# A change to a kernel

A Trainium2 kernel in raw Bass. Each change is traced through the code before it is run; then its result is given, and at the end why.

## The inputs

From the reference program:

~~~python
D_MODEL = 1024
BATCH = 1
SEQ = 256
DEPTH = 2
D_MIX = D_MODEL
D_MLSTM = D_MIX // 2
D_SB = D_MIX - D_MLSTM
H_MLSTM = 4
DH_MLSTM = D_MLSTM // H_MLSTM
H_SB = 8
DH_SB = D_SB // H_SB
CONV_K = 4
MLSTM_CHUNK = 64
SB_BLOCK = 128
P_IN = 4 * D_MLSTM + 2 * H_MLSTM + 3 * D_SB
D_FF_DENSE = 2752
N_EXPERTS = 8
TOP_K = 2
D_FF_EXPERT = 3584
N_DENSE_LAYERS = (DEPTH + 1) // 2
N_MOE_LAYERS = DEPTH // 2
EPS = 1e-6
M_INIT = -1e30
kernel_name = 'hybrid_mlstm_stickbreak_moe'
_drawn_inputs = setup_inputs
def setup_inputs(seed: int = 0) -> dict:
    key = jax.random.key(seed)
    ks = jax.random.split(key, 20)
    f32 = jnp.float32
    nrm = lambda k, shape, fan_in: jax.random.normal(k, shape, f32) * (fan_in ** -0.5)
    return {
        'x': jax.random.normal(ks[0], (BATCH, SEQ, D_MODEL), f32),
        'norm_mix_g': 1.0 + 0.02 * jax.random.normal(ks[1], (DEPTH, D_MODEL), f32),
        'w_in': nrm(ks[2], (DEPTH, D_MODEL, P_IN), D_MODEL),
        'b_igate': 0.1 * jax.random.normal(ks[3], (DEPTH, H_MLSTM), f32),
        'b_fgate': 3.0 + 3.0 * jax.random.uniform(ks[4], (DEPTH, H_MLSTM), f32),
        'conv_w': nrm(ks[5], (DEPTH, CONV_K, 2 * D_MLSTM), CONV_K),
        'conv_b': 0.02 * jax.random.normal(ks[6], (DEPTH, 2 * D_MLSTM), f32),
        'g_mlstm': 1.0 + 0.02 * jax.random.normal(ks[7], (DEPTH, D_MLSTM), f32),
        'g_sb': 1.0 + 0.02 * jax.random.normal(ks[8], (DEPTH, D_SB), f32),
        'w_out': nrm(ks[9], (DEPTH, D_MIX, D_MODEL), D_MIX),
        'norm_ffn_g': 1.0 + 0.02 * jax.random.normal(ks[10], (DEPTH, D_MODEL), f32),
        'ffn_w_gate': nrm(ks[11], (N_DENSE_LAYERS, D_MODEL, D_FF_DENSE), D_MODEL),
        'ffn_w_up': nrm(ks[12], (N_DENSE_LAYERS, D_MODEL, D_FF_DENSE), D_MODEL),
        'ffn_w_down': nrm(ks[13], (N_DENSE_LAYERS, D_FF_DENSE, D_MODEL), D_FF_DENSE),
        'w_router': nrm(ks[14], (N_MOE_LAYERS, D_MODEL, N_EXPERTS), D_MODEL),
        'moe_w_gate': nrm(ks[15], (N_MOE_LAYERS, N_EXPERTS, D_MODEL, D_FF_EXPERT), D_MODEL),
        'moe_w_up': nrm(ks[16], (N_MOE_LAYERS, N_EXPERTS, D_MODEL, D_FF_EXPERT), D_MODEL),
        'moe_w_down': nrm(ks[17], (N_MOE_LAYERS, N_EXPERTS, D_FF_EXPERT, D_MODEL), D_FF_EXPERT),
        'norm_final_g': 1.0 + 0.02 * jax.random.normal(ks[18], (D_MODEL,), f32),
    }
def setup_inputs(seed=0):
    import zlib
    import numpy as np
    out = dict(_drawn_inputs(seed))
    spreads = {}
    factors = {'b_igate': 38.205,
     'conv_b': 3.439,
     'g_mlstm': 2.902,
     'norm_final_g': 8.381,
     'g_sb': 3.972,
     'norm_ffn_g': 3.289}
    for name, (base, spread) in spreads.items():
        noise = np.random.default_rng([zlib.crc32(name.encode()), seed]).standard_normal(out[name].shape)
        drawn = base * np.exp(spread * noise) if base else spread * noise
        out[name] = __import__('jax').numpy.asarray(drawn.astype(out[name].dtype))
    for name, factor in factors.items():
        out[name] = (out[name] * factor).astype(out[name].dtype)
    return out
~~~

## The kernel

This version passes the check below. Parts that the changes do not touch are left out, as marked.

~~~python
from contextlib import ExitStack
import concourse.bass as bass
from concourse import mybir
F32 = mybir.dt.float32
F32R = mybir.dt.float32r
BF16 = mybir.dt.bfloat16
I32 = mybir.dt.int32
ALU = mybir.AluOpType
ACT = mybir.ActivationFunctionType
AX = mybir.AxisListType
P = 128
TT = 2
D = 1024
KC = D // P
DEPTH = 2
HM, DHM = 4, 128
HS, DHS = 8, 64
CONV_K = 4
DM = HM * DHM
GATES = 4 * DM
SBC = GATES + 2 * HM
FG = HM * KC
# ... lines 23 to 25 left out
FB = 512
NEG = -1e30
EPS = 1e-6
NRAW = 6
NSPLIT = 3
PIECE = 2048
QS, KS, VS, QM, KM, VM, OM = range(7)
BLOCKS = 7
FIRST_COLUMN = [SBC, SBC + 512, SBC + 1024, 0, DM, 2 * DM, 3 * DM]
OUT_PIECES = (2, 3, 0, 1)
MIX_PIECES = 2 * BLOCKS + 4
DENSE_FULL = F_DENSE // FB
TAIL = F_DENSE - DENSE_FULL * FB
FFN_PIECES = 6 * DENSE_FULL + 3
EB = F_EXPERT // FB
JOB_PIECES = 6 * EB
MIX_BASE = [0, MIX_PIECES + FFN_PIECES]
FFN_BASE = MIX_PIECES
MOE_BASE = 2 * MIX_PIECES + FFN_PIECES
# ... lines 45 to 51 stand in the diff
def down_piece(f, half, blocks):
    return 8 + 6 * f + half if f < blocks - 1 else 6 * blocks - 2 + half
class Loop:
    def __init__(self):
        self.reg, self.per = None, {}
    def at(self, kind, value):
        return value if self.reg is None else self.reg * self.per[kind] + value
# ... lines 59 to 65 stand in the diff
    with ExitStack() as ctx:
        def sb(name, shape, dt=F32):
            return ctx.enter_context(nc.sbuf_tensor(name, shape, dt))
        def sem(name):
            return ctx.enter_context(nc.semaphore(name))
        raw = sb("raw", [P, NRAW, PIECE])
        whi = sb("whi", [P, NSPLIT, PIECE], F32R)
        wlo = sb("wlo", [P, NSPLIT, PIECE], F32R)
# ... lines 74 to 76 left out
        xT_hi = sb("xT_hi", [P, KC, TT * P], F32R)
        xT_lo = sb("xT_lo", [P, KC, TT * P], F32R)
# ... lines 79 to 86 left out
        more = sb("more", [P, 1664])
# ... lines 88 to 94 left out
        ident = sb("ident", [P, P])
# ... lines 96 to 110 left out
        convp = sb("convp", [P, KC, DEPTH * (CONV_K + 1)])
        wif = sb("wif", [P, DEPTH, 64])
        wif_hi = sb("wif_hi", [P, DEPTH, 64], F32R)
# ... lines 114 to 116 left out
        gT = sb("gT", [P, 2 * DEPTH, KC])
# ... lines 118 to 136 left out
        ps = ctx.enter_context(nc.psum_tensor("ps", [P, 8, 512], F32))
        qkp = scratch[:, 0:2080].rearrange("p (c t) -> p c t", c=8)
# ... lines 139 to 145 stand in the diff
        decay = pT = shift
        squares = more[:, P:P + 1024].rearrange("p (a t) -> p a t", a=2)
        unused = [v.rearrange("p (t d) -> p t d", t=TT) for v in
                  (scratch[:, 1536:1792], scratch[:, 1792:2048], more[:, 1152:1408], more[:, 1408:])]
        silu = scratch[:, 0:1024]
        prod = scratch[:, 1024:2048]
        slots = more[:, 0:TT * P].rearrange("p (a t) -> p a t", a=2)
# ... lines 153 to 155 left out
        diag = more[:, 1152:1152 + TT * P].rearrange("p (t n) -> p t n", t=TT)
        xT_f = qkc
        def later_keys(part, a):
            step = 768 * part + 384 * a + 256 + P
# ... lines 160 to 173 left out
        arrived = [sem(f"arrived{i}") for i in range(NRAW)]
        hi_ready = sem("hi_ready")
        lo_ready = sem("lo_ready")
        piece_used = sem("piece_used")
        x_in = [sem("x_in0"), sem("x_in1")]
# ... lines 179 to 187 stand in the diff
        hT_ready = sem("hT_ready")
        diag_ready = sem("diag_ready")
# ... lines 190 to 197 left out
        eps_ready = sem("eps_ready")
        consts = sem("consts")
# ... lines 200 to 207 stand in the diff
        h_ready = sem("h_ready")
        ssq_ready = sem("ssq_ready")
# ... lines 210 to 297 left out
        MIX_SEAM, FFN_SEAM, ROUTE_SEAM = (0, 2), 1, 3
        PER_JOB = {"piece": JOB_PIECES, "block": EB, "job": 1, "tile": TT, "half": 2, "stored": 16,
                   "part": 2 * TT}
        @block.sync
        def _(sp):
            loop = Loop()
            def load(i, parts):
                if loop.reg is not None or i >= NRAW:
                    sp.wait_ge(lo_ready, loop.at("piece", i - NRAW + 1))
                for place, src in parts:
                    sp.dma_start(place, src).then_inc(arrived[i % NRAW], 16)
            def cols(i, w, half, c0, n=FB):
                v = raw[:, i % NRAW, :].rearrange("p (k n) -> p k n", k=4)
                rows_ = w[half * 512:(half + 1) * 512, bass.ds(c0, n)]
                load(i, [(v, rows_.rearrange("(k p) n -> p k n", p=P))])
            def two_rows(i, w, r0):
                v = raw[:, i % NRAW, :].rearrange("p (k n) -> p k n", k=2)
                load(i, [(v, w[bass.ds(r0, 256), :].rearrange("(k p) n -> p k n", p=P))])
            def mixer(l):
# ... lines 317 to 334 stand in the diff
            for half in range(2):
                cols(n + half, wg, half, 0)
            for half in range(2):
                cols(n + 2 + half, wu, half, 0)
            with sp.Fori(0, DENSE_FULL - 1) as r:
                loop.reg, loop.per = r, {"piece": 6}
                for half in range(2):
                    cols(n + 4 + half, wg, half, (r + 1) * FB)
                for half in range(2):
                    cols(n + 6 + half, wu, half, (r + 1) * FB)
                for half in range(2):
                    two_rows(n + 8 + half, wd, r * FB + 256 * half)
            loop.reg = None
            n += 6 * DENSE_FULL - 2
            c0 = DENSE_FULL * FB
            for w in (wg, wu):
                v = raw[:, n % NRAW, 0:KC * TAIL].rearrange("p (k n) -> p k n", k=KC)
# ... lines 352 to 359 left out
            def job(e, next_rows=False):
# ... lines 361 to 363 left out
                for f in range(EB):
# ... lines 365 to 371 left out
                    if f == 3 and next_rows:
                        sp.wait_ge(x_sent, 16 * 2 * TT)
                        sp.wait_ge(xg_ps, loop.at("half", 2))
# ... lines 375 to 384 left out
            sp.wait_ge(table_ready, 1)
# ... lines 386 to 392 left out
            for t in range(TT):
                for c in range(2):
                    if c == 0:
                        sp.wait_ge(y_first, t + 1)
                    else:
                        sp.wait_ge(y_ready, Y_FINAL + t + 1)
                    cs = slice(512 * c, 512 * c + 512)
                    sp.dma_start(out[0, t * P:(t + 1) * P, cs], y[:, t, cs]).then_inc(stored, 16)
            sp.wait_ge(stored, 16 * 2 * TT)
        @block.gpsimd
        def _(pool):
# ... lines 404 to 411 left out
            pool.affine_select(out=ident[:], in_=ident[:], compare_op=ALU.not_equal, fill=1.0, base=0,
                               pattern=[[-1, P]], channel_multiplier=1).then_inc(ident_ready, 1)
# ... lines 414 to 441 left out
            pool.wait_ge(spare_ready, 1)
# ... lines 443 to 452 stand in the diff
            pool.dma_start(wr[:], w_router[0].rearrange("(k p) e -> p k e", p=P)).then_inc(small_in, 16)
# ... lines 454 to 545 left out
            of, names, back, part = (extra[:, i] for i in range(4))
            for r in range(EXTRA):
# ... lines 548 to 552 left out
                for t in range(TT):
                    table_op(pool.tensor_tensor(part, job_pos[:, t, 0:E], of, ALU.mult))
                    table_op(pool.tensor_tensor(part, part, back, ALU.add))
                    sum_of(job_pos[:, t, E + r:E + r + 1], part)
                    table_op(pool.tensor_tensor(part, job_w[:, t, 0:E], of, ALU.mult))
                    sum_of(job_w[:, t, E + r:E + r + 1], part)
# ... lines 559 to 562 left out
            for t in range(TT):
                for c in range(2):
                    pool.indirect_dma_start(
                        picked[t][c], None, o_by_slot,
# ... lines 567 to 573 stand in the diff
            done = [0]
            steps = [0]
# ... lines 576 to 579 left out
            def split(i):
                act.wait_ge(arrived[i % NRAW], arrival(i, loop))
                if loop.reg is not None or i >= NSPLIT:
                    act.wait_ge(piece_used, loop.at("piece", i - NSPLIT + 1))
                act.activation(whi[:, i % NSPLIT, :], raw[:, i % NRAW, :], ACT.Copy
                               ).then_inc(hi_ready, 1)
            def split_upto(i):
                while done[0] <= i:
                    split(done[0])
                    done[0] += 1
            def tables(name):
                act.preload_act_table_set(name)
            def square(u, m):
                c, t = m // TT, m % TT
                n = 3 * TT * u
                if u == 0:
                    act.wait_ge(x_in[t], 16)
                elif u < 4:
                    act.wait_ge(h_ready, 4 * (u - 1) + m + 1)
                elif m < 2 * TT - 1:
                    act.wait_ge(part_done[m], jobs)
                else:
                    act.wait_ge(job_done, jobs + 1)
                cs = slice(512 * c, 512 * c + 512)
                act.activation(y[:, t, cs], h[:, t, cs], ACT.Square, scale=D ** -0.5,
                               accum_out=ssq[:, 2 * t + c:2 * t + c + 1]).then_inc(ssq_ready, 1)
                if c == 0:
                    act.wait_ge(ssq_ready, n + 2 * t + 1)
                    act.activation(ssq_eps[:, t:t + 1], ssq[:, 2 * t:2 * t + 1], ACT.Identity,
                                   bias=eps[:]).then_inc(ssq_ready, 1)
            def root(u, t):
                act.wait_ge(ssq_ready, 3 * TT * u + 2 * TT + t + 1)
# ... lines 612 to 618 stand in the diff
                        act.wait_ge(piece_used, MIX_BASE[0] + MIX_PIECES)
                    act.activation(to[:, k, :], turned(s, half, c), ACT.Copy,
                                   scale=gT[:, s, k:k + 1]).then_inc(hT_hi_ready, 1)
            def rb_copy(s):
                act.wait_ge(rb_ps, s + 1)
                act.activation(rb[:], ps[:, 5, 0:256], ACT.Copy).then_inc(rb_ready, 1)
            def xT_copy_half(q, half, bank):
                for t in range(TT):
                    act.wait_ge(xT_ps, 2 * q + t + 1)
                    act.activation(xT_hi[:, 4 * half:4 * half + 4, t * P:(t + 1) * P],
                                   ps[:, bank + t, :].rearrange("p (c t) -> p c t", t=P), ACT.Copy
                                   ).then_inc(xT_hi_ready, 1)
            def seam(s):
                square(s, 0)
                square(s, 1)
                hT_copy(s, 0, xT_hi)
                square(s, 2)
                root(s, 0)
                square(s, 3)
                root(s, 1)
                hT_copy(s, 1, xT_hi)
# ... lines 640 to 664 stand in the diff
                split_upto(n + 2)
                def evacuate(b):
                    act.wait_ge(piece_used, n + 2 * b + 2)
                    bank = ps[:, 2 * (b % 2):2 * (b % 2) + 2, :]
                    if b == VM:
                        act.wait_ge(vm_ones, 1)
                    if b == VS and l == 0:
                        act.wait_ge(zero_rows, 16 * (E - 1))
                    act.wait_ge(rstd_ready, s + 1)
                    for t in range(TT):
                        if b == VM:
                            ins = act.activation(vm[:, t, :, 0:DHM],
                                                 bank[:, t, :].rearrange("p (h d) -> p h d", h=HM),
                                                 ACT.Copy, scale=rstd[:, t:t + 1])
                        else:
                            ins = act.activation((om if b == OM else vs)[:, t, :], bank[:, t, :],
                                                 ACT.Copy, scale=rstd[:, t:t + 1])
                        if t == 0:
                            ins.then_inc(act_step, 1)
                            steps[0] += 1
                    ins.then_inc(rows_out, 1)
# ... lines 686 to 690 left out
                def gate_columns():
                    act.wait_ge(gcol_ps, l + 1)
                    v = ps[:, 6, 64:80].rearrange("p (m t h) -> p m t h", m=2, t=TT)
                    act.activation(acol[:], v[:, 0], ACT.Copy).then_inc(gcol, 1)
                    act.activation(emcol[:], v[:, 1], ACT.Exp, scale=-1.0).then_inc(gcol, 1)
# ... lines 696 to 713 left out
                def soft(p):
# ... lines 715 to 718 left out
                    act.activation(zt[:], zt[:], ACT.Exp, scale=-1.0).then_inc(act_step, 1)
# ... lines 720 to 722 left out
                    if p < 3:
                        act.wait_ge(softp_ready, 4 * l + p + 1)
                        act.activation(soft_hi, softp[:], ACT.Copy).then_inc(soft_hi_ready, 1)
# ... lines 726 to 729 left out
                def pair_rows(p):
                    act.wait_ge(av_ps, 4 * l + p + 1)
                    c = 512 + p * P
                    act.activation(y[:, :, c:c + P], ps[:, 7, 0:256].rearrange(
                        "p (t d) -> p t d", t=TT), ACT.Copy).then_inc(av_out, 1)
# ... lines 735 to 750 stand in the diff
                        if i == 5:
                            gate_columns()
# ... lines 753 to 775 left out
                split_upto(n + 2 * BLOCKS + 2)
# ... lines 777 to 783 left out
                act.activation(msc[:, 3, :], msc[:, 2, :], ACT.Sqrt, scale=1.0 / DHM, bias=eps[:]
                               ).then_inc(mrms, 1)
                split_upto(n + 2 * BLOCKS + 3)
                xT_copy_half(q + 1, 0, 0)
                split_upto(n + 2 * BLOCKS + 4)
# ... lines 789 to 794 stand in the diff
            seam(FFN_SEAM)
            split_upto(FFN_BASE + 2)
# ... lines 797 to 800 left out
            def hid_high_dense(f, width=1024):
                act.wait_ge(prod_ready, loop.at("block", f + 1))
                act.activation(hid_hi[:, f % 2, 0:width], prod[:, 0:width], ACT.Copy
                               ).then_inc(hid_hi_ready, 1)
            n = FFN_BASE
            for i in range(4):
                if i == 1:
                    rb_copy(FFN_SEAM)
                split_upto(n + i + 3)
# ... lines 810 to 846 left out
            def gathered(o):
                for half in range(2):
                    act.wait_ge(xg_ps, loop.at("half", 2 * o + half + 1))
                    act.activation(xT_hi[:, 4 * half:4 * half + 4, 0:P],
                                   ps[:, 2 + half, :].rearrange("p (c t) -> p c t", t=P),
                                   ACT.Copy).then_inc(xg_hi_ready, 1)
            def scatter_matrix():
                act.wait_ge(scatT_ps, loop.at("job", 2 - E))
                act.activation(scatT[:], ps[:, 6, 0:256].rearrange("p (t c) -> p t c", t=TT),
                               ACT.Copy).then_inc(scatT_ready, 1)
# ... lines 857 to 901 left out
            def start_of_job(first=False):
                if first:
                    for k in range(KC):
                        if k % 2 == 0:
                            act.wait_ge((xg_first, xg_ps)[k // 2 % 2], k // 4 + 1)
                        act.activation(xT_hi[:, k, 0:P], first_rows(k), ACT.Copy,
                                       scale=gT[:, ROUTE_SEAM, k:k + 1]).then_inc(xg_first_hi, 1)
# ... lines 909 to 939 left out
        def _(dve):
            loop = Loop()
            done = [0]
# ... lines 943 to 947 left out
            def both(step):
# ... lines 949 to 952 left out
            def split(i):
                dve.wait_ge(hi_ready, loop.at("piece", i + 1))
                dve.tensor_tensor(wlo[:, i % NSPLIT, :], raw[:, i % NRAW, :],
                                  whi[:, i % NSPLIT, :].bitcast(F32), ALU.subtract).then_inc(lo_ready, 1)
            def split_upto(i):
                while done[0] <= i:
                    split(done[0])
                    done[0] += 1
# ... lines 961 to 976 left out
            def token_diagonal(s):
                reciprocals(s)
                for t in range(TT):
                    dve.tensor_scalar(diag[:, t, :], ident[:], rstd[:, t:t + 1], None, ALU.mult
                                      ).then_inc(diag_ready, 1)
            def hT_rest(s, half):
                for c in range(4):
                    k = 4 * half + c
                    if c % 2 == 0:
                        dve.wait_ge(hT_hi_ready, 8 * s + k + 2)
                    dve.scalar_tensor_tensor(xT_lo[:, k, :], turned(s, half, c), gT[:, s, k:k + 1],
                                             xT_hi[:, k, :].bitcast(F32), ALU.mult, ALU.subtract
                                             ).then_inc(hT_ready, 1)
            def seam(s, used, first_piece):
                add_rows(used, s)
                split_upto(first_piece + 1)
                hT_rest(s, 1)
                token_diagonal(s)
                split_upto(first_piece + 2)
            def xT_rest_half(q, half, bank):
                for t in range(TT):
                    dve.wait_ge(xT_hi_ready, 2 * q + t + 1)
                    v = slice(4 * half, 4 * half + 4), slice(t * P, (t + 1) * P)
                    dve.tensor_tensor(xT_lo[:, v[0], v[1]],
                                      ps[:, bank + t, :].rearrange("p (c t) -> p c t", t=P),
                                      xT_hi[:, v[0], v[1]].bitcast(F32), ALU.subtract
                                      ).then_inc(xT_ready, 1)
            def mixer(l):
                n, q, s = MIX_BASE[l], 2 * l, MIX_SEAM[l]
                if l:
                    dve.wait_ge(hid_ready, DENSE_FULL + 1)
# ... lines 1008 to 1033 stand in the diff
                    dve.wait_ge(piece_used, n + 2 * b + 2)
                    dve.wait_ge(rb_ready, s + 1)
                    bank = ps[:, 2 * (b % 2):2 * (b % 2) + 2, :].rearrange(
                        "p b (c t) -> p (b c) t", t=256)
                    if b == QS:
                        ins = dve.scalar_tensor_tensor(qsT[:], bank, DHS ** -0.5, token_scale(4),
                                                       ALU.mult, ALU.mult)
                    else:
                        g = b - QM
                        to = ksT[:] if b == KS else qkp[:, 4 * g:4 * g + 4, 3:259]
                        ins = dve.tensor_tensor(to, bank, token_scale(4), ALU.mult)
                    ins.then_inc(cols_out, 1)
                def convolve(g, part):
                    dve.wait_ge(cols_out, 4 * l + g + 3)
                    for tap in range(CONV_K):
# ... lines 1049 to 1066 left out
                def gate_inputs():
                    dve.wait_ge(grow_ps, l + 1)
                    dve.wait_ge(small_in, SMALL)
# ... lines 1070 to 1125 left out
                        dve.tensor_tensor(y[:, t, 512:], y[:, t, 512:], g[:, 512:], ALU.mult
                                          ).then_inc(y_ready, 1)
# ... lines 1128 to 1134 stand in the diff
                        if i == 2:
                            gate_inputs()
# ... lines 1137 to 1143 stand in the diff
                        if i % 2 == 0 and 4 <= i <= 10:
                            soft(i // 2 - 2)
                        if i in (8, 10):
                            split_upto(n + i + 3)
# ... lines 1148 to 1155 left out
                split_upto(n + 2 * BLOCKS + 2)
# ... lines 1157 to 1183 left out
            def add_rows(used, s):
                for m in range(4):
# ... lines 1186 to 1192 left out
                    part = h[:, t, 512 * c:512 * c + 512]
                    dve.tensor_tensor(part, part, ps[:, 4 + 2 * t + c, :], ALU.add).then_inc(h_ready, 1)
# ... lines 1195 to 1305 left out
            def add_job():
                dve.wait_ge(job_done, loop.at("job", 1))
                dve.wait_ge(picked_added, 4)
                for c in range(2):
                    for t in range(TT):
                        m = TT * c + t
                        dve.wait_ge(scat_ps, loop.at("part", m + 5 - 4 * E))
# ... lines 1313 to 1413 left out
        def _(pe):
            loop = Loop()
            def passes(acc, x_hi, x_lo, w_hi, w_lo, start, stop, weights_move):
                for m, (a, b) in enumerate(((x_hi, w_hi), (x_lo, w_hi), (x_hi, w_lo))):
                    lhs, rhs = (a, b) if weights_move else (b, a)
                    ins = pe.matmul(acc, lhs, rhs, start=start and m == 0, stop=stop and m == 2,
                                    skip_group_check=True)
                return ins
            def piece(i, k):
                pe.wait_ge(lo_ready, loop.at("piece", i + 1))
                return (whi[:, i % NSPLIT, :].rearrange("p (k n) -> p k n", k=k),
                        wlo[:, i % NSPLIT, :].rearrange("p (k n) -> p k n", k=k))
            def keep_busy(n, bank):
                for _ in range(n):
                    pe.matmul(ps[:, bank, 0:P], zero_b[:], zero_b[:], start=True, stop=True,
                              skip_group_check=True)
            def transpose_y(tiles, half, t, bank):
                pe.wait_ge(y_ready, tiles + t + 1)
                for c in range(4):
                    c0 = 512 * half + c * P
                    ins = pe.transpose(ps[:, bank + t, c * P:(c + 1) * P], y[:, t, c0:c0 + P],
# ... lines 1435 to 1444 stand in the diff
                    c0 = 512 * half + c * P
                    ins = pe.transpose(turned(s, half, c)[:, t * P:(t + 1) * P], h[:, t, c0:c0 + P],
# ... lines 1447 to 1469 stand in the diff
            def token_scales(s):
# ... lines 1471 to 1502 left out
            def columns_out(i, half, bank, between=None):
                hi, lo = piece(i, 4)
                for c in range(4):
                    acc = ps[:, bank + c // 2, 256 * (c % 2):256 * (c % 2) + 256]
                    for k in range(4):
                        kk = 4 * half + k
# ... lines 1509 to 1515 left out
            def tokens_out(i, half, bank, between=None):
                hi, lo = piece(i, 4)
                for t in range(TT):
                    s = slice(t * P, (t + 1) * P)
                    for k in range(4):
                        kk = 4 * half + k
# ... lines 1522 to 1527 left out
            def two_rows_out(i, hi_of, lo_of, first, last, chunks=(0, 1), tiles=(0, 1), seam=None):
                hi, lo = piece(i, 2)
                order = [(t, c) for t in tiles for c in range(2)]
                if last:
                    order = [(t, c) for c in range(2) for t in tiles]
                for m, (t, c) in enumerate(order):
                    s = slice(c * 512, (c + 1) * 512)
                    for kk in chunks:
                        ins = passes(ps[:, 4 + 2 * t + c, :], hi_of(kk, t), lo_of(kk, t),
                                     hi[:, kk, s], lo[:, kk, s], start=first and kk == 0,
                                     stop=last and kk == 1, weights_move=True)
# ... lines 1539 to 1541 left out
                        transpose_h(seam, 0, m - 1)
                if 1 in chunks and 1 in tiles:
# ... lines 1544 to 1553 stand in the diff
                    pe.wait_ge(wif_ready, 1)
                    for k in range(KC):
                        w = slice(HM * k, HM * k + FG + HM)
                        ins = passes(ps[0:FG + HM, 7, 0:256], xT_hi[:, k, :], xT_lo[:, k, :],
# ... lines 1558 to 1569 stand in the diff
                        for t in range(TT):
                            c = 64 + 8 * m + 4 * t
                            ins = pe.transpose(ps[:, 6, c:c + HM], rows[r][:, t * P:(t + 1) * P],
                                               ident[0:HM, 0:HM])
# ... lines 1574 to 1586 left out
                def head_values(hd):
# ... lines 1588 to 1592 left out
                    acc = ps[:, HEAD_BANK[hd], :]
# ... lines 1594 to 1630 left out
                for b in range(BLOCKS):
# ... lines 1632 to 1635 left out
                    elif b == KM:
# ... lines 1637 to 1639 left out
                    for half in range(2):
                        i = 2 * b + half
                        out_of = tokens_out if b in (VS, VM, OM) else columns_out
                        if b == 0:
                            first_columns_out(n + i, half, s)
# ... lines 1645 to 1655 stand in the diff
                            pair_values(i // 2 - 3)
                        if i % 2 == 0 and 4 <= i <= 10:
# ... lines 1658 to 1663 left out
                def out_rows(i, chunks=(0, 1), tiles=(0, 1)):
                    c0 = 2 * OUT_PIECES[i]
                    two_rows_out(n + 2 * BLOCKS + i,
                                 lambda kk, t: xT_hi[:, c0 + kk, t * P:(t + 1) * P],
                                 lambda kk, t: xT_lo[:, c0 + kk, t * P:(t + 1) * P],
# ... lines 1669 to 1690 left out
            pe.wait_ge(ident_ready, 1)
# ... lines 1692 to 1708 left out
            def down(i, f):
                pe.wait_ge(hid_ready, loop.at("block", f + 1))
                for half in range(2):
                    def part(v):
# ... lines 1713 to 1728 left out
            for m in range(2):
                pe.wait_ge((scaled, up_scaled)[m], DENSE_FULL)
                pe.wait_ge(lo_ready, n + 1)
                hi = whi[:, n % NSPLIT, 0:KC * TAIL].rearrange("p (k n) -> p k n", k=KC)
                lo = wlo[:, n % NSPLIT, 0:KC * TAIL].rearrange("p (k n) -> p k n", k=KC)
# ... lines 1734 to 1744 left out
            hi, lo = piece(n, 2)
            hv = [v[:, DENSE_FULL % 2, 0:512].rearrange("p (k t) -> p k t", k=2)
                  for v in (hid_hi, hid_lo)]
            for m in range(4):
# ... lines 1749 to 1751 left out
                for kk, k0 in ((0, 0), (1, 64)):
                    ins = passes(ps[:, 4 + 2 * t + c, :], hv[0][k0:, kk, ts], hv[1][k0:, kk, ts],
                                 hi[k0:, kk, cs], lo[k0:, kk, cs], start=False, stop=kk == 1,
                                 weights_move=True)
# ... lines 1756 to 1762 left out
            for half in range(2):
# ... lines 1764 to 1766 left out
                for k in range(4 * half, 4 * half + 4):
                    pe.wait_ge(hT_hi_ready, 8 * s + k + 1)
# ... lines 1769 to 1786 left out
            def gather(o, first=False):
# ... lines 1788 to 1791 left out
                for c in range(KC):
# ... lines 1793 to 1795 left out
                    to = first_rows(c) if first else ps[:, 2 + c // 4, P * (c % 4):P * (c % 4) + P]
# ... lines 1797 to 1807 left out
            def product(i, bank, gathering=None):
                for half in range(2):
                    if gathering is not None:
                        pe.wait_ge(xg_ready, loop.at("half", 2 * gathering + half + 1))
                    hi, lo = piece(n + i + half, 4)
                    for k in range(4):
                        kk = 4 * half + k
# ... lines 1815 to 1826 left out
            def down_piece_job(f, half):
                hi, lo = piece(n + down_piece(f, half, EB), 2)
                last = f == EB - 1 and half == 1
                order = [(kk, c) for kk in range(2) for c in range(2)]
                if last:
                    order = [(kk, c) for c in range(2) for kk in range(2)]
# ... lines 1833 to 1901 left out
def arrival(i, loop):
    last = FFN_BASE + FFN_PIECES - 1
    more = 16 if i >= last and (i - last) % NRAW == 0 else 0
    n = 16 * (i // NRAW + 1) + more
    return n if loop.reg is None else loop.reg * (16 * (loop.per["piece"] // NRAW)) + n
_INS = ['x', 'w_in', 'b_igate', 'b_fgate', 'conv_w', 'conv_b', 'g_mlstm', 'g_sb',
        'w_out', 'norm_ffn_g', 'ffn_w_gate', 'ffn_w_up', 'ffn_w_down', 'w_router', 'moe_w_gate',
        'moe_w_up', 'moe_w_down', 'norm_final_g']
def kernel(**inputs):
    import numpy as np
# ... lines 1912 to 1914 left out
    arrays, args = {}, []
    for name in _INS:
        a = np.ascontiguousarray(inputs[name])
        arrays[f"in_{name}_dram"] = a
        args.append(nc.dram_tensor(f"in_{name}_dram", a.shape, mybir.dt.from_np(a.dtype),
                                   kind="ExternalInput").ap())
    w = inputs["w_in"][:, :, GATES:SBC].reshape(DEPTH, KC, P, 2, HM).transpose(2, 0, 3, 1, 4)
    arrays["w_gates_dram"] = np.ascontiguousarray(w.reshape(P, DEPTH * 2 * FG))
    args.append(nc.dram_tensor("w_gates_dram", (P, DEPTH * 2 * FG), F32, kind="ExternalInput").ap())
# ... lines 1924 to 1929 stand in the diff
    return r.results[0]["out_dram"]
~~~

## The check

Each version is built for the chip and then run in the instruction-level simulator with its race detector on. The run must end, and the outputs must be finite and agree with the reference within bounds. A version can fail by a data race, a semaphore race, a deadlock, NaN or inf, wrong values, a read of memory that it has not written, or a refusal by the build. The simulator fills memory that was never written with NaN and refuses most reads of bytes that still belong to an earlier tile.

## Change 1, to the kernel above

~~~diff
--- before.py
+++ after.py
@@ -45,7 +45,7 @@
 EXTRA = 3
 HEAD_BANK = (4, 5, 0, 1)
 GATHER_BANK = (2, 3, 4, 6)
-BEFORE_X, BEFORE_PIECE, BEFORE_CHOICE, BEFORE_SLOTS = 30, 44, 36, 8
+BEFORE_X, BEFORE_CHOICE, BEFORE_SLOTS = 58, 36, 8
 JOBS = E + EXTRA
 def gate_piece(f, half):
     return half if f == 0 else 4 + 6 * (f - 1) + half
@@ -59,7 +59,7 @@
 DUMP = E * P
 def trunk(nc, x, w_in, b_igate, b_fgate, conv_w, conv_b, g_mlstm, g_sb, w_out,
           norm_ffn_g, ffn_w_gate, ffn_w_up, ffn_w_down, w_router, moe_w_gate, moe_w_up,
-          moe_w_down, norm_final_g, w_gates, g_columns, out):
+          moe_w_down, norm_final_g, w_gates, g_columns, x_columns, conv_columns, out):
     max_rows = nc.dram_tensor("max_rows", (DEPTH, HM, TT * P), F32, kind="Internal").ap()
     x_by_slot = nc.dram_tensor("x_by_slot", (DUMP + 2 * TT * P, D), F32, kind="Internal").ap()
     o_by_slot = nc.dram_tensor("o_by_slot", ((E - 1) * P, D), F32, kind="Internal").ap()
@@ -139,7 +139,6 @@
         no_keys = sticks[:, 0:P]
         soft_hi = sticks[:, P:P + 768].rearrange("p (b t) -> p b t", b=2)
         soft_lo = sticks[:, P + 768:].rearrange("p (b t) -> p b t", b=2)
-        convrow = more[0:10, P:P + 1024]
         zt = more[:, P:P + 768].rearrange("p (b t) -> p b t", b=2)
         softp = more[:, P + 768:].rearrange("p (b t) -> p b t", b=2)
         aT = zt
@@ -179,9 +178,13 @@
         small_in = sem("small_in")
         zero_ready = sem("zero_ready")
         ident_ready = sem("ident_ready")
-        first_half_in = sem("first_half_in")
+        xc_in = [sem("xc_in0"), sem("xc_in1"), sem("xc_in2")]
+        half_in = [sem("half_in0"), sem("half_in1")]
         first_hi = sem("first_hi")
         first_lo = sem("first_lo")
+        second_hi = sem("second_hi")
+        second_lo = sem("second_lo")
+        convp_in = sem("convp_in")
         gT_in = sem("gT_in")
         hT_ps = sem("hT_ps")
         hT_hi_ready = sem("hT_hi_ready")
@@ -200,8 +203,6 @@
         vm_ones = sem("vm_ones")
         wif_in = sem("wif_in")
         pool_step = sem("pool_step")
-        conv_ps = sem("conv_ps")
-        convp_ready = sem("convp_ready")
         wif_hi_ready = sem("wif_hi_ready")
         wif_ready = sem("wif_ready")
         sums_out = sem("sums_out")
@@ -317,18 +318,31 @@
                 n = MIX_BASE[l]
                 for b in range(BLOCKS):
                     for half in range(2):
-                        if (l, b, half) != (0, 0, 0):
+                        if (l, b) != (0, 0):
                             cols(n + 2 * b + half, w_in[l], half, FIRST_COLUMN[b])
+                        if (l, b, half) == (0, 1, 0):
+                            for t in range(TT):
+                                sp.dma_start(h[:, t, :], x[0, t * P:(t + 1) * P, :]
+                                             ).then_inc(x_in[t], 16)
                 for i in range(4):
                     two_rows(n + 2 * BLOCKS + i, w_out[l], 256 * OUT_PIECES[i])
-            for t in range(TT):
-                sp.dma_start(h[:, t, :], x[0, t * P:(t + 1) * P, :]).then_inc(x_in[t], 16)
-            sp.dma_start(raw[:, 0, 0:PIECE // 2].rearrange("p (k n) -> p k n", k=2),
-                         w_in[0][0:2 * P, FIRST_COLUMN[0]:FIRST_COLUMN[0] + FB]
-                         .rearrange("(k p) n -> p k n", p=P)).then_inc(first_half_in, 16)
-            sp.dma_start(raw[:, 0, PIECE // 2:].rearrange("p (k n) -> p k n", k=2),
-                         w_in[0][2 * P:4 * P, FIRST_COLUMN[0]:FIRST_COLUMN[0] + FB]
-                         .rearrange("(k p) n -> p k n", p=P)).then_inc(arrived[0], 16)
+            def first_columns(g, k0, k1):
+                sp.dma_start(xT_f[:, k0:k1, :],
+                             x_columns[:, TT * P * k0:TT * P * k1].rearrange("p (k t) -> p k t", t=TT * P)
+                             ).then_inc(xc_in[g], 16)
+            def first_rows_of(i, part, to):
+                sp.dma_start(raw[:, i, PIECE // 2 * part:PIECE // 2 * (part + 1)]
+                             .rearrange("p (k n) -> p k n", k=2),
+                             w_in[0][(4 * i + 2 * part) * P:(4 * i + 2 * part + 2) * P,
+                                     FIRST_COLUMN[0]:FIRST_COLUMN[0] + FB]
+                             .rearrange("(k p) n -> p k n", p=P)).then_inc(to, 16)
+            first_columns(0, 0, 2)
+            first_rows_of(0, 0, half_in[0])
+            first_columns(1, 2, 4)
+            first_rows_of(0, 1, arrived[0])
+            first_columns(2, 4, 8)
+            first_rows_of(1, 0, half_in[1])
+            first_rows_of(1, 1, arrived[1])
             mixer(0)
             n = FFN_BASE
             wg, wu, wd = ffn_w_gate[0], ffn_w_up[0], ffn_w_down[0]
@@ -443,10 +457,6 @@
             pool.tensor_copy(spare_row[:].rearrange("p t c -> p (t c)"), iota_i[:, 0:2 * TT]
                              ).then_inc(spare_ready, 1)
             for l in range(DEPTH):
-                r0 = l * (CONV_K + 1)
-                pool.dma_start(convrow[r0:r0 + CONV_K, :], conv_w[l]).then_inc(small_in, 16)
-                pool.dma_start(convrow[r0 + CONV_K:r0 + CONV_K + 1, :],
-                               conv_b[l:l + 1, :]).then_inc(small_in, 16)
                 for i, b in enumerate((b_igate, b_fgate)):
                     pool.dma_start(gbias[:, l, i:i + 1],
                                    b[l].rearrange("(h o) -> h o", o=1)).then_inc(small_in, 16)
@@ -567,7 +577,7 @@
                         bass.IndirectOffsetOnAxis(ap=slot_out[:, t, c:c + 1], axis=0)
                         ).then_inc(picked_in, 16)
         CONSTS = 11
-        SMALL = 16 * 9
+        SMALL = 16 * 5
         @block.scalar
         def _(act):
             loop = Loop()
@@ -612,7 +622,7 @@
                 act.activation(rms[:, t:t + 1], ssq[:, 2 * t + 1:2 * t + 2], ACT.Sqrt,
                                bias=ssq_eps[:, t:t + 1]).then_inc(rms_ready, 1)
             def hT_copy(s, half, to):
-                act.wait_ge(hT_ps, 4 * s + 2 * half + TT)
+                act.wait_ge(hT_ps, 4 * (s - 1) + 2 * half + TT)
                 for c in range(4):
                     k = 4 * half + c
                     if s == FFN_SEAM and k == 2 * OUT_PIECES[3]:
@@ -640,25 +650,38 @@
             def mixer(l):
                 n, q, s = MIX_BASE[l], 2 * l, MIX_SEAM[l]
                 if l == 0:
+                    def xT_high(k0, k1):
+                        for k in range(k0, k1):
+                            act.activation(xT_hi[:, k, :], xT_f[:, k, :], ACT.Copy,
+                                           scale=gT[:, s, k:k + 1]).then_inc(hT_hi_ready, 1)
+                    def high_part(i, c0, c1, ready):
+                        act.activation(whi[:, i, c0:c1], raw[:, i, c0:c1], ACT.Copy).then_inc(ready, 1)
                     act.wait_ge(gT_in, 16)
-                    hT_copy(s, 0, xT_hi)
-                    act.wait_ge(first_half_in, 16)
-                    act.activation(whi[:, 0, 0:PIECE // 2], raw[:, 0, 0:PIECE // 2], ACT.Copy
-                                   ).then_inc(first_hi, 1)
+                    act.wait_ge(xc_in[0], 16)
+                    xT_high(0, 2)
+                    act.wait_ge(half_in[0], 16)
+                    high_part(0, 0, 512, first_hi)
+                    high_part(0, 512, 1024, first_hi)
+                    act.wait_ge(xc_in[1], 16)
+                    xT_high(2, 4)
                     act.wait_ge(arrived[0], 16)
-                    act.activation(whi[:, 0, PIECE // 2:], raw[:, 0, PIECE // 2:], ACT.Copy
-                                   ).then_inc(hi_ready, 1)
-                    done[0] = 1
+                    high_part(0, 1024, PIECE, hi_ready)
+                    act.wait_ge(xc_in[2], 16)
+                    xT_high(4, 8)
+                    act.wait_ge(half_in[1], 16)
+                    high_part(1, 0, 1024, second_hi)
+                    act.wait_ge(arrived[1], 16)
+                    high_part(1, 1024, PIECE, hi_ready)
+                    done[0] = 2
+                    split_upto(n + 2)
+                    act.wait_ge(wif_in, 16)
+                    act.activation(wif_hi[:], wif[:], ACT.Copy).then_inc(wif_hi_ready, 1)
                     square(s, 0)
                     square(s, 1)
-                    split_upto(n + 1)
-                    hT_copy(s, 1, xT_hi)
                     square(s, 2)
                     root(s, 0)
                     square(s, 3)
                     root(s, 1)
-                    act.wait_ge(wif_in, 16)
-                    act.activation(wif_hi[:], wif[:], ACT.Copy).then_inc(wif_hi_ready, 1)
                     act.wait_ge(consts, CONSTS)
                 else:
                     seam(s)
@@ -735,16 +758,12 @@
                 for b in range(BLOCKS):
                     for half in range(2):
                         i = 2 * b + half
-                        if i == 1:
+                        if i == 2 - l:
                             rb_copy(s)
                         if i < 13:
                             split_upto(n + i + 3)
                         if half == 1 and b in (VS, VM, OM):
                             evacuate(b)
-                        if i == 2 and l == 0:
-                            act.wait_ge(conv_ps, 1)
-                            act.activation(convp[:], ps[:, 6, 128:208].rearrange(
-                                "p (c k) -> p c k", c=KC), ACT.Copy).then_inc(convp_ready, 1)
                         if i == 2:
                             gate_rows()
                             tables("exp_and_others")
@@ -789,6 +808,7 @@
                 split_upto(n + 2 * BLOCKS + 5)
             act.dma_start(gT[:].rearrange("p s k -> p (s k)"), g_columns).then_inc(gT_in, 16)
             act.dma_start(wif[:].rearrange("p l c -> p (l c)"), w_gates).then_inc(wif_in, 16)
+            act.dma_start(convp[:].rearrange("p c k -> p (c k)"), conv_columns).then_inc(convp_in, 16)
             tables("sqrt_and_others")
             act.wait_ge(eps_ready, 1)
             mixer(0)
@@ -1008,26 +1028,38 @@
                 dve.memset(qkp[:, :, 0:3], 0.0).then_inc(dve_step, 1)
                 steps[0] += 1
                 if l == 0:
+                    def xT_low(k0, k1):
+                        for k in range(k0, k1):
+                            dve.wait_ge(hT_hi_ready, k + 1)
+                            dve.scalar_tensor_tensor(xT_lo[:, k, :], xT_f[:, k, :], gT[:, s, k:k + 1],
+                                                     xT_hi[:, k, :].bitcast(F32), ALU.mult,
+                                                     ALU.subtract).then_inc(hT_ready, 1)
+                    def low_part(i, c0, c1, ready):
+                        dve.tensor_tensor(wlo[:, i, c0:c1], raw[:, i, c0:c1],
+                                          whi[:, i, c0:c1].bitcast(F32), ALU.subtract
+                                          ).then_inc(ready, 1)
                     dve.wait_ge(gT_in, 16)
-                    hT_rest(s, 0)
+                    xT_low(0, 2)
                     dve.wait_ge(first_hi, 1)
-                    dve.tensor_tensor(wlo[:, 0, 0:PIECE // 2], raw[:, 0, 0:PIECE // 2],
-                                      whi[:, 0, 0:PIECE // 2].bitcast(F32), ALU.subtract
-                                      ).then_inc(first_lo, 1)
+                    low_part(0, 0, 512, first_lo)
+                    dve.wait_ge(first_hi, 2)
+                    low_part(0, 512, 1024, first_lo)
+                    xT_low(2, 4)
                     dve.wait_ge(hi_ready, 1)
-                    dve.tensor_tensor(wlo[:, 0, PIECE // 2:], raw[:, 0, PIECE // 2:],
-                                      whi[:, 0, PIECE // 2:].bitcast(F32), ALU.subtract
-                                      ).then_inc(lo_ready, 1)
-                    done[0] = 1
-                    split_upto(n + 1)
-                    hT_rest(s, 1)
-                    dve.wait_ge(ident_ready, 1)
-                    token_diagonal(s)
+                    low_part(0, 1024, PIECE, lo_ready)
+                    xT_low(4, 8)
+                    dve.wait_ge(second_hi, 1)
+                    low_part(1, 0, 1024, second_lo)
+                    dve.wait_ge(hi_ready, 2)
+                    low_part(1, 1024, PIECE, lo_ready)
+                    done[0] = 2
+                    split_upto(n + 2)
                     dve.wait_ge(wif_hi_ready, 1)
                     dve.tensor_tensor(wif_lo[:], wif[:], wif_hi[:].bitcast(F32), ALU.subtract
                                       ).then_inc(wif_ready, 1)
+                    dve.wait_ge(ident_ready, 1)
+                    token_diagonal(s)
                     dve.wait_ge(consts, CONSTS)
-                    split_upto(n + 2)
                 else:
                     seam(s, n, n)
                 def evacuate(b):
@@ -1128,7 +1160,9 @@
                 for b in range(BLOCKS):
                     for half in range(2):
                         i = 2 * b + half
-                        if half == 1 and b in (QS, KS, QM, KM):
+                        if l == 0 and i == 2:
+                            evacuate(QS)
+                        if half == 1 and b in (QS, KS, QM, KM) and (l, b) != (0, QS):
                             evacuate(b)
                         if i < 13 and i not in (8, 10):
                             split_upto(n + i + 3)
@@ -1137,7 +1171,7 @@
                         if i == 3:
                             gate_rows()
                         if i == 8:
-                            dve.wait_ge(convp_ready, 1)
+                            dve.wait_ge(convp_in, 16)
                             convolve(0, 0)
                         if i == 10:
                             convolve(1, 0)
@@ -1435,10 +1469,7 @@
                                        ident[:])
                 ins.then_inc(xT_ps, 1)
             def transpose_h(s, half, t):
-                if s == 0:
-                    pe.wait_ge(x_in[t], 16)
-                else:
-                    pe.wait_ge(h_ready, 4 * (s - 1) + 2 * half + t + 1)
+                pe.wait_ge(h_ready, 4 * (s - 1) + 2 * half + t + 1)
                 if half == 1 and s < ROUTE_SEAM:
                     pe.wait_ge(hT_ready, 8 * s + 4)
                 for c in range(4):
@@ -1447,23 +1478,30 @@
                                        ident[:])
                 ins.then_inc(hT_ps, 1)
             def first_columns_out(i, half, s):
-                if i:
+                if i > 1:
                     pe.wait_ge(lo_ready, i + 1)
                 hi, lo = (v[:, i % NSPLIT, :].rearrange("p (k n) -> p k n", k=4) for v in (whi, wlo))
                 for two in range(2):
-                    if i == 0:
-                        pe.wait_ge((first_lo, lo_ready)[two], 1)
-                    for c in range(4):
+                    both = (2 * two, 2 * two + 1)
+                    order = [(c, k) for c in range(4) for k in both]
+                    if i == 0 and two == 0:
+                        order = [(c, k) for k in both for c in range(4)]
+                    if i == 1:
+                        pe.wait_ge((second_lo, lo_ready)[two], (1, 2)[two])
+                    if (i, two) == (0, 1):
+                        pe.wait_ge(lo_ready, 1)
+                    for c, k in order:
                         acc = ps[:, c // 2, 256 * (c % 2):256 * (c % 2) + 256]
-                        for k in (2 * two, 2 * two + 1):
-                            kk = 4 * half + k
-                            if c == 0:
-                                pe.wait_ge(hT_ready, 8 * s + kk + 1)
-                            ins = passes(acc, xT_hi[:, kk, :], xT_lo[:, kk, :],
-                                         hi[:, k, c * P:(c + 1) * P], lo[:, k, c * P:(c + 1) * P],
-                                         start=half == 0 and k == 0 and c % 2 == 0,
-                                         stop=half == 1 and k == 3, weights_move=False)
-                    if half == 0 and two == 0:
+                        kk = 4 * half + k
+                        if c == 0:
+                            pe.wait_ge(hT_ready, 8 * s + kk + 1)
+                            if i == 0 and two == 0:
+                                pe.wait_ge(first_lo, k + 1)
+                        ins = passes(acc, xT_hi[:, kk, :], xT_lo[:, kk, :],
+                                     hi[:, k, c * P:(c + 1) * P], lo[:, k, c * P:(c + 1) * P],
+                                     start=half == 0 and k == 0 and c % 2 == 0,
+                                     stop=half == 1 and k == 3, weights_move=False)
+                    if half == 0 and two == 0 and s:
                         for t in range(TT):
                             transpose_h(s, 1, t)
                 ins.then_inc(piece_used, 1)
@@ -1544,10 +1582,6 @@
                     ins.then_inc(piece_used, 1)
             def mixer(l):
                 n, q, s = MIX_BASE[l], 2 * l, MIX_SEAM[l]
-                if l == 0:
-                    for t in range(TT):
-                        transpose_h(s, 0, t)
-                    keep_busy(BEFORE_PIECE, 6)
                 def gates():
                     if l == 0:
                         pe.wait_ge(consts, CONSTS)
@@ -1558,12 +1592,6 @@
                                      wif_hi[:, l, w], wif_lo[:, l, w],
                                      start=k == 0, stop=k == KC - 1, weights_move=False)
                     ins.then_inc(grow_ps, 1)
-                def conv_parameters():
-                    pe.wait_ge(small_in, SMALL)
-                    for c in range(KC):
-                        ins = pe.transpose(ps[:, 6, 128 + 10 * c:138 + 10 * c],
-                                           convrow[:, c * P:(c + 1) * P], ident[0:10, 0:10])
-                    ins.then_inc(conv_ps, 1)
                 def gate_columns():
                     pe.wait_ge(grows, l + 1)
                     for m, r in ((0, 6), (1, 5)):
@@ -1645,11 +1673,9 @@
                         else:
                             out_of(n + i, half, 2 * (b % 2),
                                    (l, i // 2 - 3) if i in (6, 8, 10) else None)
-                        if i == 1:
+                        if i == 2 - l:
                             token_scales(s)
                             gates()
-                        if i == 1 and l == 0:
-                            conv_parameters()
                         if i == 5:
                             gate_columns()
                         if i % 2 == 0 and 6 <= i <= 12:
@@ -1924,6 +1950,14 @@
     g = np.stack([inputs["norm_mix_g"], inputs["norm_ffn_g"]], axis=1).reshape(2 * DEPTH, KC, P)
     arrays["g_columns_dram"] = np.ascontiguousarray(g.transpose(2, 0, 1).reshape(P, 2 * DEPTH * KC))
     args.append(nc.dram_tensor("g_columns_dram", (P, 2 * DEPTH * KC), F32, kind="ExternalInput").ap())
+    arrays["x_columns_dram"] = np.ascontiguousarray(
+        inputs["x"][0].reshape(TT * P, KC, P).transpose(2, 1, 0).reshape(P, KC * TT * P))
+    args.append(nc.dram_tensor("x_columns_dram", (P, KC * TT * P), F32, kind="ExternalInput").ap())
+    c = np.concatenate([inputs["conv_w"], inputs["conv_b"][:, None, :]], axis=1)
+    c = c.reshape(DEPTH * (CONV_K + 1), KC, P).transpose(2, 1, 0)
+    arrays["conv_columns_dram"] = np.ascontiguousarray(c.reshape(P, KC * DEPTH * (CONV_K + 1)))
+    args.append(nc.dram_tensor("conv_columns_dram", (P, KC * DEPTH * (CONV_K + 1)), F32,
+                               kind="ExternalInput").ap())
     args.append(nc.dram_tensor("out_dram", (1, TT * P, D), F32, kind="ExternalOutput").ap())
     trunk(nc, *args)
     r = run_bass_kernel_spmd(nc, [arrays], core_ids=[0])
~~~

### Trace

1. Hunks in order.
 - Constants: `BEFORE_X` 58, `BEFORE_PIECE` gone.
 - Arguments: `x_columns`, `conv_columns` added; `convrow` gone.
 - Semaphores: `xc_in`, `half_in`, `second_hi`, `second_lo`, `convp_in` added; `first_half_in`, `conv_ps`, `convp_ready` gone.
 - sync: pieces 0 and 1 load in halves, x columns go into `xT_f`, and `h` loads after piece 2.
 - gpsimd: four conv DMAs gone, `SMALL` 5*16.
 - scalar: `hT_copy` base is `4 * (s - 1)`; layer 0 start rewritten; `rb_copy` at `i == 2 - l`; convp copy gone, a DMA to `convp` added.
 - vector: `xT_low` and `low_part` added; QS evacuation of layer 0 moved to i=2; `convp_in` wait.
 - tensor: seam 0 transposes gone, `first_columns_out` reordered, `token_scales` and `gates` at `2 - l`.
 - host: two arrays.

2. Host layouts. x is (256,1024), reshaped (256,8,128) and transposed (2,1,0) to (128,8,256): partition p, chunk k, token t holds x[t, 128k+p]. That is the layout of `xT_hi[:, k, :]`. The conv array is (2,5,1024), reshaped (10,8,128) and transposed to (128,8,10). The removed code put row `5l+tap`, with the bias as row 4, at `128 + 10 * c`; the index is the same. Arguments are appended as w_gates, g_columns, x_columns, conv_columns, out, which is the signature's order. Values agree.

3. Do the split loads name the right rows? `(4 * i + 2 * part) * P` gives rows 0, 256, 512, 768, each 256 rows, into raw slot i at 0:1024 or 1024:2048. `cols` would put half 1 at rows 512 to 1023, so this agrees. `arrived[0]` and `arrived[1]` get 16 each, and `arrival` wants 16 for these pieces. The first halves have their own semaphores, so no count is filled by another transfer. The skip `(l, b) != (0, 0)` drops exactly these two pieces.

4. Scalar start. `xT_high(0,2)` follows `xc_in[0]`, `(2,4)` follows `xc_in[1]`, `(4,8)` follows `xc_in[2]`; every chunk has a landed source. `high_part` of 0:512 and 512:1024 follow `half_in[0]`; 1024:2048 follows `arrived[0]`. Piece 1 repeats this with `half_in[1]` and `arrived[1]`. `hi_ready` becomes 1, 2, and 3 after `split_upto(2)`. `hT_hi_ready` reaches 8, the base for seam 1.

5. Vector start. `xT_low` waits `hT_hi_ready` k+1, and the scalar increment follows the x DMA, so the read of `xT_f` is ordered through it. gT is waited directly. `low_part` waits first_hi 1, first_hi 2, hi_ready 1, second_hi 1, hi_ready 2. Each is behind the copy of the bytes read, and behind the raw DMA through it. `lo_ready` ends at 3 and `hT_ready` at 8. All SBUF operands of the new vector instructions start at partition 0, so the Trainium skill's VectorE warning about inputs in different quadrants is not triggered.

6. Is PSUM accumulation damaged by k outside c in the first half piece? Order is (c0,k0),(c1,k0),(c2,k0),(c3,k0), then k1. `start` is true only for c0,k0 and c2,k0. Per the Trainium skill's PSUM page, a first_mm clears the whole bank's bits: bank 0 at c0, bank 1 at c2. Then c1 and c3 find clear bits and overwrite, and k1 adds everywhere. No start comes after another group's data in the same bank. The suspicion falls on the order and is met by it.

7. PE waits. k=0 needs hT_ready 1 and first_lo 1 (wlo 0:512); k=1 needs 2 and 2 (512:1024). Half two waits lo_ready 1 with hT_ready 3 and 4. Piece 1 waits second_lo 1, hT_ready 5 and 6, then lo_ready 2, hT_ready 7 and 8. The whi parts are covered because each low part follows its high part. In layer 1 `i > 1`, so the old lo_ready wait remains, and `and s` (2) keeps the transposes.

8. Is there a circular wait with `token_scales` moved to i=2? Vector before the loop: diagonal needs rms, from scalar roots, from x_in, sent by sync after piece 2 with no wait. Vector reaches lo_ready 3 before that. PE does piece 2 with lo_ready 3, then `token_scales`, then `gates`, whose wif and consts waits precede the loops of the other engines. Scalar i=0 splits piece 3 (piece_used 1), i=1 piece 4 (piece_used 2), i=2 runs `rb_copy(0)` and then piece 5 (piece_used 3). Vector i=0 and i=1 take hi_ready 4 and 5; at i=2 `evacuate(QS)` needs piece_used 2 and rb_ready 1, then piece 5 and `gate_inputs`. Vector i=3 needs piece_used 4, and PE piece 3 needs lo_ready 4, already there. The chain moves forward at each link.

9. Banks. QS stays in banks 0 and 1 while KS fills 2 and 3; the next user of 0 and 1 is piece 4, after vector i=2 issues its evacuation with no dependence on piece 4. The bank-release wait of block 2 is in left-out lines and its count is unchanged, since QS still makes the first `cols_out`. `rb_copy` reads bank 5; gates write bank 7. KS evacuation itself needs rb_ready, so work consuming ksT comes after the bank 5 read. Seam 0 no longer writes the turned banks at all.

10. Counters. hT_ps now starts at seam 1: `transpose_h` gives 4 per seam, and seam 1 half 0 waits 2, half 1 waits 4; seam 2 half 0 waits 6. All printed waits on it are in `hT_copy`. small_in: four gate-bias DMAs and wr make 5, matching `SMALL`; before it was 9 with four conv DMAs. `gate_inputs` still waits for it.

11. convp: written by one scalar-queue DMA, `convp_in` 16. Vector waits for it at i=8 before the first `convolve`, as it did for `convp_ready`. Removing `convrow` frees `more` columns without a new reader.

12. `xT_f` is `qkc`, newly written at the start. Its printed later writers are not shown in full; `convolve` at i=8 comes after vector's own reads, and scalar's reads are ordered before vector by hT_hi_ready 8. Whether a constant builder uses qkc early lies in left-out lines; nothing printed does so. `h` now lands later; `square` waits x_in per tile, and the first write to h, in `add_rows`, is far behind it.

13. Raw reuse: piece 6 waits lo_ready 1 and piece 7 waits 2, each following all the vector parts of its slot in queue order, with scalar's reads before them through first_hi, second_hi and hi_ready. PE matmuls complete in program order according to the Trainium skill's TensorE page.

14. Weighing: no printed count, layout or order breaks. The riskiest new access is the PE read of wlo slot 0 in 512-column parts, closed by `pe.wait_ge(first_lo, k + 1)`; next is the moved QS evacuation, closed by rb_ready following PE piece 2. The forecast is a pass, with the remaining doubt on unseen users of qkc and hT_ps.

Verdict before the run: it passes the check (chance of passing: 86 in 100).

### Result

The version passed the check. It also gave the right result on a Trainium2 chip.

## Why change 1 passed

A near version deadlocked:

~~~text
DeadlockException: Deadlock detected!
simulate(): machine quiescent with 23 timeline(s) still parked — deadlock:
  core 0 I-1299: parked on SemWait { wait: SyncWait { sync_type: semaphore, id: 147, ant_name: Some("ssq_ready"), wait_mode: sem_ge_imm, wait_value: Some(5), wait_reg: None }, receive_overhead_ns: 8 }
  core 0 I-2775: parked on SemWait { wait: SyncWait { sync_type: semaphore, id: 148, ant_name: Some("rms_ready"), wait_mode: sem_ge_imm, wait_value: Some(2), wait_reg: None }, receive_overhead_ns: 7 }
[cut]
~~~

From that version to this one:

~~~diff
--- before.py
+++ after.py
@@ -678,7 +678,7 @@
                     act.activation(wif_hi[:], wif[:], ACT.Copy).then_inc(wif_hi_ready, 1)
                     square(s, 0)
+                    square(s, 1)
                     square(s, 2)
                     root(s, 0)
-                    square(s, 1)
                     square(s, 3)
                     root(s, 1)
~~~

The shared counter `ssq_ready` is the fragile place in the rewritten scalar start. For `u` = 0, `square(s, 0)` raises it to 1 and, after its own wait for 1, to 2. `square(s, 1)` raises it to 3, waits for 3, and raises it to 4. `square(s, 2)` makes 5, exactly what `root(s, 0)` waits for: 3 * 2 * 0 + 2 * 2 + 0 + 1. `square(s, 3)` makes 6, the count of `root(s, 1)`. The `h` loads have no wait before them on sync, so `x_in` arrives.

The near version put `square(s, 1)` behind `root(s, 0)`. The counter was then 2 after the first square and 3 after `square(s, 2)`. The missing increments stood on the same scalar queue behind the wait for 5. That is the message's `ssq_ready` with `wait_value: Some(5)`. The wait on `rms_ready` for 2 is likely the vector engine's reciprocals, which need both roots.

The rule comes from the code's counts and in-order issue on one queue, and the message confirms it: a count must be reached by increments that do not stand behind its own wait. In the passing version `square(s, 1)` stands before `root(s, 0)`.

The trace in hindsight. The forecast was right. Step 8 decided it, tracing the moved waits across the four engines; its numbers recount correctly. It passed over the counter that the near version broke: it says only "diagonal needs rms, from scalar roots, from x_in" and never counts `ssq_ready` to 5 and 6. Step 9 left the bank-release wait to left-out lines, and step 12 left early users of `qkc` there; the closing doubt also named unseen users of `hT_ps`. The pass shows that none of these fails in the simulator, and the chip run gave the right result.

To carry over. When a start sequence is reordered around a counter that several instructions share, recount it at each wait in the new order, and check that every needed increment is issued before that wait on its own queue.
